# A change to a kernel

A Trainium2 kernel in raw Bass. Each change is traced through the code before it is run; then its result is given, and at the end why.

## The inputs

From the reference program:

~~~python
D_MODEL = 1024
BATCH = 1
SEQ = 256
DEPTH = 2
CHUNK = 64
PLE_DIM = 256
EPS = 1e-6
N_EVEN = (DEPTH + 1) // 2
N_ODD = DEPTH // 2
MIX_WIDTH = D_MODEL
A_HEADS = 8
A_HEAD_DIM = MIX_WIDTH // 2 // A_HEADS
A_WIDTH = A_HEADS * A_HEAD_DIM
GMLP_BLOCK = 128
B_WIDTH = MIX_WIDTH - A_WIDTH
CONV_W = 3
AB_IN = 2 * A_WIDTH + 3 * B_WIDTH
C_HEAD_DIM = 128
C_HEADS = D_MODEL // C_HEAD_DIM
C_WIDTH = C_HEADS * C_HEAD_DIM
D_FF = ((8 * D_MODEL // 3 + 127) // 128) * 128
N_EXPERTS = 8
TOP_K = 2
E_FF = 7 * D_MODEL // 2
kernel_name = "hybrid_gmlp_shortconv_hgrn2_moe_trunk"
_drawn_inputs = setup_inputs
def setup_inputs(seed: int = 0) -> dict:
    key = jax.random.key(seed)
    ks = iter(jax.random.split(key, 32))
    f32 = jnp.float32
    def nrm(shape, scale):
        return jax.random.normal(next(ks), shape, f32) * scale
    return {
        "x": nrm((BATCH, SEQ, D_MODEL), 1.0),
        "p": nrm((DEPTH, BATCH, SEQ, PLE_DIM), 1.0),
        "norm_g": 1.0 + nrm((DEPTH, 4, D_MODEL), 0.1),
        "w_in_ab": nrm((N_EVEN, D_MODEL, AB_IN), D_MODEL ** -0.5),
        "a_ln_g": 1.0 + nrm((N_EVEN, A_WIDTH), 0.1),
        "a_ln_b": nrm((N_EVEN, A_WIDTH), 0.1),
        "a_ws": nrm((N_EVEN, A_HEADS, GMLP_BLOCK, GMLP_BLOCK), GMLP_BLOCK ** -0.5),
        "a_bs": 1.0 + nrm((N_EVEN, A_HEADS, GMLP_BLOCK), 0.1),
        "b_conv": nrm((N_EVEN, CONV_W, B_WIDTH), CONV_W ** -0.5),
        "w_out_ab": nrm((N_EVEN, MIX_WIDTH, D_MODEL), MIX_WIDTH ** -0.5),
        "ffn_w_gu": nrm((N_EVEN, D_MODEL, 2 * D_FF), D_MODEL ** -0.5),
        "ffn_w_down": nrm((N_EVEN, D_FF, D_MODEL), D_FF ** -0.5),
        "w_in_c": nrm((N_ODD, D_MODEL, 4 * C_WIDTH), D_MODEL ** -0.5),
        "lb_param": nrm((DEPTH, C_WIDTH), 0.5),
        "c_onorm_g": 1.0 + nrm((N_ODD, C_WIDTH), 0.1),
        "w_out_c": nrm((N_ODD, C_WIDTH, D_MODEL), C_WIDTH ** -0.5),
        "w_router": nrm((N_ODD, D_MODEL, N_EXPERTS), D_MODEL ** -0.5),
        "b_router": nrm((N_ODD, N_EXPERTS), 0.01),
        "e_w_gu": nrm((N_ODD, N_EXPERTS, D_MODEL, 2 * E_FF), D_MODEL ** -0.5),
        "e_w_down": nrm((N_ODD, N_EXPERTS, E_FF, D_MODEL), E_FF ** -0.5),
        "ple_w_proj": nrm((DEPTH, PLE_DIM, D_MODEL), PLE_DIM ** -0.5),
        "ple_w_gate": nrm((DEPTH, D_MODEL, D_MODEL), D_MODEL ** -0.5),
    }
def setup_inputs(seed=0):
    import zlib
    import numpy as np
    out = dict(_drawn_inputs(seed))
    spreads = {}
    factors = {}
    for name, (base, spread) in spreads.items():
        noise = np.random.default_rng([zlib.crc32(name.encode()), seed]).standard_normal(out[name].shape)
        drawn = base * np.exp(spread * noise) if base else spread * noise
        out[name] = __import__('jax').numpy.asarray(drawn.astype(out[name].dtype))
    for name, factor in factors.items():
        out[name] = (out[name] * factor).astype(out[name].dtype)
    return out
~~~

## The kernel

This version passes the check below. Parts that the changes do not touch are left out, as marked.

~~~python
from contextlib import ExitStack
import concourse.bass as bass
from concourse import mybir
ALU = mybir.AluOpType
ACT = mybir.ActivationFunctionType
AXX = mybir.AxisListType.X
F32 = mybir.dt.float32
F32R = mybir.dt.float32r
BF16 = mybir.dt.bfloat16
I32 = mybir.dt.int32
U8 = mybir.dt.uint8
P = 128
# ... lines 13 to 16 left out
N = 512
EPS = 1e-6
V_N00, V_N02, V_N10, V_N12, V_LB0, V_LB1, V_ABS, V_CONV, V_ON, V_COLS = 0, 8, 16, 24, 32, 40, 48, 56, 68, 76
def trunk(nc, x_d, pT_d, columns_d, norm_g, w_in_ab, a_ln_g, a_ln_b, wsT_d, w_out_ab, ffn_w_gu,
# ... lines 21 to 23 left out
    T = SEQ // P
    KT = D // P
    HK = KT // 2
    FF = ffn_w_down.shape[1]
    FB = FF // 256
    E = e_w_down.shape[1]
    EF = e_w_down.shape[2]
    EU = EF // N
    ITEM = 6 * EU
# ... lines 33 to 43 left out
    G_PLE0 = G_FFN + 3 * FB
# ... lines 45 to 48 left out
    with ExitStack() as ctx:
# ... lines 50 to 72 left out
        before = sb("before", [P, P], BF16)
# ... lines 74 to 90 left out
        PS = ctx.enter_context(nc.psum_tensor("PS", [P, 8, N], F32))
# ... lines 92 to 107 left out
        PAIRS = (FB - 3) // 2 - 1
# ... lines 109 to 132 left out
        acc = area(0, 2).rearrange("p (t n) -> p t n", t=T)
# ... lines 134 to 158 left out
        hi_done, lo_done, used = sem("hi_done"), sem("lo_done"), sem("used")
# ... lines 160 to 178 left out
        silu_done, h_ready, cur_step = sem("silu_done"), sem("h_ready"), sem("cur_step")
# ... lines 180 to 196 left out
        ye_act, sc_done, acc_done = sem("ye_act"), sem("scattered"), sem("acc_done")
# ... lines 198 to 240 left out
        def _(sp):
# ... lines 242 to 268 left out
            with sp.Fori(0, (FB - 1) // 2) as it:
# ... lines 270 to 272 left out
            load_down(G_PLE0 - 1, FB - 1)
# ... lines 274 to 303 left out
            def load_item(i, e, following):
                with sp.Fori(0, EU - 1) as u:
                    unit_gu(G_MOE + 4, e, u + 1, i * EU + u)
                    unit_down(G_MOE + 8, e, u, i * EU + u)
                if following is not None:
                    unit_gu(G_MOE + ITEM - 2, following, 0, i * EU)
                    unit_down(G_MOE + ITEM + 2, e, EU - 1, i * EU)
                else:
                    unit_down(G_MOE + ITEM - 2, e, EU - 1, i * EU)
# ... lines 313 to 336 left out
        def _(pool):
# ... lines 338 to 427 left out
            pool.dma_start(acc, ybuf[0:SEQ, :].rearrange("(t p) n -> p t n", p=P)).then_inc(y_loaded, 16)
            pool.dma_start(xn[:, :, :], ybuf[SEQ:ROWS, :].rearrange("(t p) n -> p t n", p=P)).then_inc(y_loaded, 16)
            pool.wait_ge(used, last_item * (EU * 2 * RING) + (2 * (G_MOE + ITEM - 4)))
# ... lines 431 to 435 left out
        def _(pe):
# ... lines 437 to 442 left out
            def part(g, s, t, pair, h, first, last):
                for j in (2 * s, 2 * s + 1):
                    r = slice(j * N, (j + 1) * N)
                    tok = slice(t * P, (t + 1) * P)
                    m = split_matmul(PS[:, banks_of[pair][t], :], xT_hi[:, HK * h + j, tok], xT_lo[:, HK * h + j, tok],
                                     w_hi[:, g % RING, r], w_lo[:, g % RING, r],
                                     first and j == 0, last and j == HK - 1)
                return m
            def half_granule(g, pair, h, first, last, turns=0):
                for s in range(2):
                    pe.wait_ge(lo_done, turns * 2 * RING + (2 * g + s + 1))
                    for t in range(T):
                        m = part(g, s, t, pair, h, first, last)
                    m.then_inc(used, 1)
            def seg(g, pair, h, t, first, last, ready=None, closing=False, turns=0):
                if ready is not None:
                    pe.wait_ge(xT_ready, 2 * (ready + t) + h + 1)
                for s in range(2):
                    if t == 0:
                        pe.wait_ge(lo_done, turns * 2 * RING + (2 * g + s + 1))
                    m = part(g, s, t, pair, h, first, last)
# ... lines 464 to 468 left out
            def tile_by_tile(granules, ready, turn=(), closing=False, turns=0):
                for t in range(T):
                    for g, pair, h, first, last in granules:
                        if g == granules[-1][0] and t < len(turn):
                            turn[t]()
                        seg(g, pair, h, t, first, last, ready, closing and last, turns)
# ... lines 475 to 548 left out
            def ffn_turn(n, b):
                pe.wait_ge(h_ready, n)
# ... lines 551 to 607 left out
            pe.wait_ge(hT_ready, FB - 1)
            down_half(G_FFN + 13, 0, PAIRS)
            ffn_turn(FB, 4)
            down_half(G_FFN + 13, 1, PAIRS)
            ffn_last(G_PLE0 - 1, FB)
# ... lines 613 to 821 left out
            def turned_tokens(b, block=he):
                if b < 3:
                    return [block[:, b * P + a:b * P + a + 32] for a in range(0, CAP, 32)]
                return [block[:, k * P + CAP:(k + 1) * P] for k in range(3)]
            def down_round(g, j, r, c, start, stop, block=he):
                return strips(4 + c, turned_tokens(2 * j + r, block), raw_part(g + j, r)[:, c * N:(c + 1) * N], start, stop)
            def wide_round(g, j, r, start):
                tokens, w = turned_tokens(2 * j + r), raw_part(g + j, r)
                def bank4(k):
                    return pe.matmul(PS[32 * k:32 * (k + 1), 4, :], tokens[k], w[:, 0:N], start=start, stop=True,
                                     skip_group_check=True)
                def bank5(k):
                    return pe.matmul(PS[32 * k:32 * (k + 1), 5, 0:N // 2], tokens[k], w[:, N:N + N // 2], start=start,
                                     stop=True, skip_group_check=True)
                def rest(k):
                    c = k % 2 * (N // 2)
                    return pe.matmul(PS[CAP:P, 4 + k // 2, c:c + N // 2], tokens[k], w[:, N + N // 2:2 * N],
                                     start=start and k != 1, stop=True, skip_group_check=True)
                rest(0)
                bank4(0)
                bank5(1)
                rest(1)
                bank4(1)
                bank5(2)
                rest(2)
                bank5(0)
                return bank4(2)
            def unit_down(g, n, turns, first=False):
                pe.wait_ge(hT_ready, n)
                for j in range(2):
                    for r in range(2):
                        landed(g + j, r, turns)
                        m = wide_round(g, j, r, first and j == 0 and r == 0)
                        m.then_inc(used, 1)
            def unit_down_last(g, n, turns, first=False):
                pe.wait_ge(hT_ready, n)
                for j in range(2):
                    for r in range(2):
                        landed(g + j, r, turns)
                        for c in range(2):
                            m = down_round(g, j, r, c, first and j == 0 and r == 0, True)
                        m.then_inc(used, 1)
            def last_down(g, n, turns):
                pe.wait_ge(hT_ready, n)
                for j, r, c in ((0, 0, 0), (0, 0, 1), (0, 1, 0), (0, 1, 1), (1, 0, 0), (1, 1, 0), (1, 0, 1), (1, 1, 1)):
                    if c == 0:
                        landed(g + j, r, turns)
                    m = down_round(g, j, r, c, False, j == 1 and r == 1, he_last)
                    if c == 1:
                        m.then_inc(used, 1)
                    elif j == 1 and r == 1:
                        m.then_inc(y_half, 1)
            def item(i, last, first=False):
                if first:
                    pe.wait_ge(silu_done, FB + 1)
                    unit_gu(G_MOE + 4, 0, (0,))
                else:
                    pe.wait_ge(h_ready, i * EU + (FB + 1))
                    unit_gu(G_MOE + 4, i * EU, (0,))
                if last:
                    turn_sel()
                else:
                    pe.wait_ge(sel_ready, i + 3)
                    turn_rows()
                if first:
                    pe.wait_ge(h_ready, FB + 1)
                unit_gu(G_MOE + 4, i * EU, (1,))
                pe.wait_ge(y_evac, i + 1)
                down = unit_down_last if last else unit_down
                down(G_MOE + 8, i * EU + (FB + 1), i * EU, True)
                with pe.Fori(1, EU - 1 if last else EU) as u:
                    pe.wait_ge(go_act, i * EU + u)
                    pe.wait_ge(go_dve, i * EU + u)
                    pe.wait_ge(h_ready, i * EU + u + (FB + 1))
                    unit_gu(G_MOE + 4, i * EU + u)
                    down(G_MOE + 8, i * EU + u + (FB + 1), i * EU + u)
                if last:
                    pe.wait_ge(pT_ready, 2)
                    proj_half(1, G_MOE, 0, 0, (0, 2))
                    pe.wait_ge(selT_ready, 1)
                    last_down(G_MOE + ITEM - 2, i * EU + (FB + EU), i * EU)
            warm(3)
            pe.wait_ge(xn_ready, T)
            pe.wait_ge(sel_ready, 1)
            for quarter in range(4):
                gather(quarter)
            unit_gu(G_MOE, 0, (0,), True)
            pe.wait_ge(sel_ready, 2)
            turn_rows()
            unit_gu(G_MOE, 0, (1,))
            item(0, False, True)
            pe.wait_ge(table_ready, 1)
            last_item = pe.value_load(itab[0:1, 0:1], min_val=E - 1, max_val=ITEMS - 1)
            with pe.Fori(1, last_item) as i:
                item(i, False)
            item(last_item, True)
            def scatter(t, c):
                pe.matmul(PS[:, (4, 1)[t] + c, :], selT[0:CAP, t, :], ye[0:CAP, c * N:(c + 1) * N], start=True, stop=True,
                          skip_group_check=True).then_inc(sc_done, 1)
            for c in range(2):
                pe.wait_ge(ye_act, c + 1)
                pe.wait_ge(ye_rest, c + 1)
                scatter(0, c)
            proj_half(1, G_MOE, 1, 0, (0, 2))
            for c in range(2):
                scatter(1, c)
            turn_x(4, 0, True)
            hold(6, 0)
            for t in range(T):
                for j in range(4):
                    if t == 0 and j == 2:
                        turn_x(4, 1, True)
                    seg(G_MOE + 1 + j, OUT_FINAL + j // 2, j % 2, t, j % 2 == 0, j % 2 == 1, 5 * T, j % 2 == 1)
        @block.scalar
        def _(act):
            def hi(g, turns=0):
                for s in range(2):
                    part = slice(s * HW, (s + 1) * HW)
                    if g >= RING:
                        act.wait_ge(used, turns * 2 * RING + (2 * (g - RING) + s + 1))
                    act.wait_ge(raw_full[raw_slot(g)][s], raw_count(g, turns))
                    act.activation(w_hi[:, g % RING, part], raw_part(g, s), ACT.Copy).then_inc(hi_done, 1)
            def product(g, turns=0):
                act.wait_ge(used, turns * 2 * RING + 2 * g)
            def his(a, b):
                for g in range(a, b):
                    hi(g)
            def xT_half(t, n, v, b, final=False):
                act.wait_ge(xT_psum, 2 * T * n + 2 * t + b + 1)
                if v is None:
                    act.activation(xT_hi[:, HK * b:HK * (b + 1), t * P:(t + 1) * P],
                                   PS[:, tile_bank(t, final) + b, :].rearrange("p (k c) -> p k c", k=HK),
                                   ACT.Copy).then_inc(xT_act, 1)
                    return
                for j in range(HK):
                    kt, src = HK * b + j, PS[:, tile_bank(t, final) + b, j * P:(j + 1) * P]
                    m = act.activation(xT_hi[:, kt, t * P:(t + 1) * P], src, ACT.Copy,
                                       scale=vcol[:, v + kt:v + kt + 1])
                m.then_inc(xT_act, 1)
            def xT(t, n, v, final=False):
                for b in range(2):
                    xT_half(t, n, v, b, final)
            def square_y(t, c, src):
                act.activation(junk[:, t * D + c * N:t * D + (c + 1) * N], src, ACT.Square, scale=ROOT,
                               accum_out=ss[:, 2 * c + t:2 * c + t + 1]).then_inc(y_squared, 1)
            def square_psum(t, c):
                square_y(t, c, PS[:, 4 + 2 * t + c, :])
            def square_x(t):
                act.activation(junk[:, t * D:(t + 1) * D], x[:, t, :], ACT.Square, scale=ROOT,
                               accum_out=ss[:, 4 + t:5 + t]).then_inc(ss_ready, 1)
            def square_half(t, c):
                act.wait_ge(x_ready, x_count(3, t, c))
                act.activation(junk[:, t * D + c * N:t * D + (c + 1) * N], x[:, t, c * N:(c + 1) * N], ACT.Square, scale=ROOT,
                               accum_out=ss[:, 2 * c + t:2 * c + t + 1]).then_inc(ss_ready, 1)
            def by_tile(dst, src, func, n, signal):
                act.wait_ge(rstd_ready, T * n + T)
# ... lines 978 to 1066 left out
            hT(FB - 1, 2)
            ffn_block(1, PAIRS)
            act.wait_ge(hT_psum, FB)
            act.activation(hT_last[0], PS[:, 0, :].rearrange("p (k c) -> p k c", k=HK), ACT.Copy).then_inc(hT_act, 1)
            def pT(n):
                act.wait_ge(p_full, 16 * n)
                act.activation(pT_split[n - 1][0], pT_in.rearrange("p (k c) -> p k c", c=P), ACT.Copy).then_inc(pT_act, 1)
# ... lines 1074 to 1076 left out
            pT(1)
# ... lines 1078 to 1152 left out
                act.wait_ge(qk_ready, 9)
                act.wait_ge(o_done, t + 1)
                act.activation(osq[t], PS[:, o_bank(t):o_bank(t) + 2, :].rearrange("p b n -> p (b n)"),
                               ACT.Square).then_inc(o_sq, 1)
            for t in range(T):
                if t == 0:
                    act.wait_ge(gate_half, 1)
                else:
                    product(G_INC + 16)
                act.activation(gg[:, t, N:D], PS[:, 2 + t, :], ACT.Silu, scale=rstd(2, t)).then_inc(g_evac, 1)
                if t == 0:
                    hi(71)
                    act.wait_ge(onorm_full, 16)
                    xT(0, 4, V_ON)
            xT(1, 4, V_ON)
            def x_columns(t):
                act.wait_ge(xT_psum, 2 * T * 5 + 2 * t + 2)
                act.activation(x_cols[:, t, HK:KT, :],
                               PS[:, tile_bank(t, False) + 1, :].rearrange("p (k c) -> p k c", k=HK), ACT.Copy).then_inc(columns_by_act, 1)
            def scale_x(t):
                act.wait_ge(rstd_ready, 3 * T + t + 1)
                act.activation(xn[:, t, :], x[:, t, :], ACT.Copy, scale=rstd(3, t)).then_inc(xn_ready, 1)
            for c in range(2):
                act.wait_ge(y_half, Y_OUTC + c + 1)
                square_psum(0, c)
            square_half(0, 0)
            square_half(0, 1)
            x_columns(0)
            for c in range(2):
                product(G_OUTC + 2 + 2 * c)
                square_psum(1, c)
            scale_x(0)
            square_half(1, 0)
            square_half(1, 1)
            x_columns(1)
            scale_x(1)
            for quarter in (0, 2):
                act.wait_ge(gat_done, quarter + 1)
                for k in (2 * quarter, 2 * quarter + 1):
                    m = act.activation(xe[:, k, :], PS[:, GATHERED[quarter], (k % 2) * P:(k % 2) * P + CAP], ACT.Copy,
                                       scale=vcol[:, V_N12 + k:V_N12 + k + 1])
                m.then_inc(xg_act, 1)
            act.wait_ge(lg_max, 1)
            act.activation(rt[:, 2 * E:4 * E], rt[:, 4 * E:6 * E], ACT.Exp).then_inc(lg_exp, 1)
            def xg(n):
                act.wait_ge(rows_turned, n)
                for k in range(HK):
                    m = act.activation(xe[:, k, :], xg_turned[:, k, :], ACT.Copy,
                                       scale=vcol[:, V_N12 + k:V_N12 + k + 1])
                m.then_inc(go_act, 1)
            def unit_silu():
                act.activation(sg[:, 0:MAIN], PS[:, 0, 0:MAIN], ACT.Silu).then_inc(silu_done, 1)
            def hi_last(j):
                for s in range(2):
                    part = slice(s * HW, (s + 1) * HW)
                    act.activation(w_hi[:, j, part], last_raw[:, j, part], ACT.Copy).then_inc(hi_done, 1)
            act.activation(wr[:, 0, 0:1], ones[:, 0:1], ACT.Silu)
            def output(g, turns):
                product(g, turns)
                banks = PS[:, 4:6, :].rearrange("p b n -> p (b n)")
                act.activation(yo[0:CAP, 0:768], banks[0:CAP, 0:768], ACT.Copy)
                for k in range(3):
                    m = act.activation(yo[32 * k:32 * (k + 1), 768:D], banks[CAP:P, 256 * k:256 * (k + 1)], ACT.Copy)
                m.then_inc(y_evac, 1)
            def item(i, last, first=False):
                product(G_MOE + 2, i * EU)
                unit_silu()
                if not first:
                    act.sem_inc(go_act, 1)
                    act.wait_ge(rows_written, i * 16)
                output(G_MOE + 4, i * EU)
                if last:
                    act.wait_ge(tsel_psum, 1)
                    act.activation(selT[0:CAP, :, :], PS[0:CAP, 3, 0:T * P].rearrange("p (t c) -> p t c", t=T),
                                   ACT.Copy).then_inc(selT_ready, 1)
# ... lines 1228 to 1235 stand in the diff
                        act.sem_inc(go_act, 1)
                if last:
# ... lines 1238 to 1243 stand in the diff
                    for t in range(T):
                        act.activation(acc[:, t, :], acc[:, t, :], ACT.Copy, scale=by_rank[:, 0, t:t + 1]).then_inc(acc_scaled, 1)
                else:
                    with act.Fori(0, EU - 2) as u:
                        unit(u, False)
                unit(EU - 2, None if last else True)
            item(0, False, True)
            act.wait_ge(table_ready, 1)
            last_item = act.value_load(itab[0:1, 0:1], min_val=E - 1, max_val=ITEMS - 1)
            with act.Fori(1, last_item) as i:
                item(i, False)
            item(last_item, True)
            ended = last_item * EU + EU
            for c in range(2):
                if c == 0:
                    act.wait_ge(y_half, Y_MOE + 1)
                else:
                    product(G_MOE, ended)
                act.activation(ye[0:CAP, c * N:c * N + MAIN], PS[0:CAP, 4 + c, 0:MAIN], ACT.Copy).then_inc(ye_act, 1)
            def square_acc(t):
                for c in range(2):
                    act.wait_ge(acc_done, T + 2 * t + c + 1)
                    square_y(t, c, acc[:, t, c * N:(c + 1) * N])
            square_acc(0)
            xT_half(0, 6, None, 0, True)
            product(G_MOE + 1, ended)
            xT_half(0, 6, None, 1, True)
            square_acc(1)
            for c in range(2):
                act.wait_ge(y_half, Y_PLE1 + c + 1)
                gate(0, c, True)
                if c == 0:
                    xT(1, 6, None, True)
            for c in range(2):
                product(G_MOE + 3 + 2 * c, ended)
                gate(1, c, True)
        @block.vector
        def _(dve):
            count = [0]
            def emit(ins):
                count[0] += 1
                ins.then_inc(dve_step, 1)
            def settle():
                dve.wait_ge(dve_step, count[0])
            def step(ins):
                emit(ins)
                settle()
            def lo_half(g, s, turns=0):
                part = slice(s * HW, (s + 1) * HW)
                dve.wait_ge(hi_done, turns * 2 * RING + (2 * g + s + 1))
                dve.tensor_tensor(w_lo[:, g % RING, part], raw_part(g, s), w_hi[:, g % RING, part].bitcast(F32),
                                  ALU.subtract).then_inc(lo_done, 1)
            def lo(g, turns=0):
                for s in range(2):
                    lo_half(g, s, turns)
            def los(a, b):
                for g in range(a, b):
                    lo(g)
            def seed(y, v):
                return dve.tensor_scalar(y.bitcast(I32), v.bitcast(I32), -0.5, float(0x5F3759DF), ALU.mult, ALU.add)
            def rsqrt(c0, c1):
                v, y, a = (nr[:, k, c0:c1] for k in range(3))
                step(seed(y, v))
                for _ in range(3):
                    step(dve.tensor_tensor(a, y, y, ALU.mult))
                    step(dve.scalar_tensor_tensor(out=a, in0=a, scalar=-0.5, in1=v, op0=ALU.mult, op1=ALU.mult))
                    step(dve.scalar_tensor_tensor(out=y, in0=a, scalar=1.5, in1=y, op0=ALU.add, op1=ALU.mult))
            def norm_x(n, t):
                dve.wait_ge(ss_ready, T * n + t + 1)
                dve.tensor_scalar(mean("x", n, t), ss[:, 4 + t:5 + t], EPS, None, ALU.add).then_inc(mean_ready, 1)
            def norm_halves(t):
                dve.wait_ge(ss_ready, 3 * T + 2 * t + 2)
                dve.tensor_scalar(mean("x", 3, t), ss[:, t:t + 1], ss[:, T + t:T + t + 1], EPS, ALU.add,
                                  ALU.add).then_inc(mean_ready, 1)
            def weigh_y(t, c, gains, src):
                dve.wait_ge(gain_full, 16 * {1: 1, 2: 2, 4: 3, 5: 4}[gains])
                m = dve.tensor_tensor(yx[:, t, c, :] if gains == 5 else yg[t][:, c, :], src, gain[:, c * N:(c + 1) * N], ALU.mult)
                emit(m)
                if t == T - 1 and c == 1 and gains < 5:
                    settle()
                    dve.sem_inc(gain_free, 1)
# ... lines 1325 to 1334 stand in the diff
                    xc = x[:, t, c * N:(c + 1) * N]
                    dve.scalar_tensor_tensor(out=xc, in0=yx[:, t, c, :] if stage == 4 else yg[t][:, c, :], scalar=y_rstd(t), in1=xc,
                                             op0=ALU.mult, op1=ALU.add).then_inc(x_ready, 1)
            def xT_half(t, n, v, b, final=False):
                dve.wait_ge(xT_act, 2 * T * (5 if final else n) + 2 * t + b + 1)
                if v is None:
                    part = (slice(None), slice(HK * b, HK * (b + 1)), slice(t * P, (t + 1) * P))
                    dve.tensor_tensor(xT_lo[part], PS[:, tile_bank(t, final) + b, :].rearrange("p (k c) -> p k c", k=HK),
                                      xT_hi[part].bitcast(F32), ALU.subtract).then_inc(xT_ready, 1)
                    return
                for j in range(HK):
                    kt, src = HK * b + j, PS[:, tile_bank(t, final) + b, j * P:(j + 1) * P]
                    dst, up = xT_lo[:, kt, t * P:(t + 1) * P], xT_hi[:, kt, t * P:(t + 1) * P].bitcast(F32)
                    m = dve.scalar_tensor_tensor(out=dst, in0=src, scalar=vcol[:, v + kt:v + kt + 1],
                                                 in1=up, op0=ALU.mult, op1=ALU.subtract)
                m.then_inc(xT_ready, 1)
            def xT(t, n, v, final=False):
                for b in range(2):
                    xT_half(t, n, v, b, final)
            dve.memset(cT[:, :, 0:2], 0.0)
            dve.wait_ge(columns_full, 16)
            xT(0, 0, V_N00)
            los(0, 3)
            xT(1, 0, V_N00)
            lo(3)
            norm_x(0, 0)
            norm_x(0, 1)
            l0, l1 = vcol[:, V_LB0:V_LB0 + 8], vcol[:, V_LB1:V_LB1 + 8]
            step(dve.tensor_tensor(lbc[:, 0, :], l0, l1, ALU.max))
            step(dve.tensor_tensor(lbc[:, 2, :], l0, lbc[:, 0, :], ALU.subtract))
            step(dve.tensor_tensor(lbc[:, 3, :], l1, lbc[:, 0, :], ALU.subtract))
            dve.sem_inc(exp_ask, 1)
            dve.wait_ge(seg_in, 2)
            ii, ir, cmp = iota_c[:, :].bitcast(I32), rt[:, 0:P].bitcast(I32), rt[:, P:2 * P]
            xr_ = rt[:, 2 * P:3 * P].bitcast(I32)
            step(dve.tensor_copy(marks[:, 0:1], ir[:, 0:1]))
            for k in range(3):
                emit(dve.tensor_scalar(marks[:, k + 1:k + 2], marks[:, 0:1], (0.0, float(P), float(ROWS))[k],
                                       None, ALU.add))
            step(dve.tensor_tensor(xr_, ii, ir, ALU.bitwise_xor))
            step(dve.tensor_tensor(cmp, ii, ir, ALU.is_gt))
            step(dve.tensor_copy(rt[:, 0:P], xr_))
            step(dve.tensor_tensor(cmp, cmp, rt[:, 0:P], ALU.mult))
            for lv in range(7):
                dve.tensor_scalar(seg[:, lv, :], cmp, float(2 ** lv), None, ALU.is_ge)
            step(dve.tensor_copy(rt[:, 0:P], ii))
            step(dve.tensor_copy(iota_c[:, :], rt[:, 0:P]))
            emit(dve.tensor_copy(ident16[:, :], ident[:, :]))
            dve.wait_ge(exp_done, 1)
            step(dve.tensor_tensor(lbc[:, 2, :], lbc[:, 0, :], lbc[:, 1, :], ALU.add))
            step(dve.reciprocal(lbc[:, 3, :], lbc[:, 2, :]))
            step(dve.tensor_tensor(lbc[:, 0, :], lbc[:, 0, :], lbc[:, 3, :], ALU.mult))
            step(dve.tensor_tensor(lbc[:, 1, :], lbc[:, 1, :], lbc[:, 3, :], ALU.mult))
            step(dve.tensor_tensor(lbc[:, 2, :], lbc[:, 0, :], lbc[:, 1, :], ALU.add))
            step(dve.tensor_tensor(lbc[:, 0, :], lbc[:, 2, :], lbc[:, 0, :], ALU.subtract))
            step(dve.tensor_scalar(lbc[:, 1, :], lbc[:, 0, :], -1.0, 1.0, ALU.mult, ALU.add))
            los(4, 8)
            dve.wait_ge(ws_full, 16)
            dve.memset(wsT[64:P, :, 0:64], 0.0).then_inc(s_wsE, 1)
            heads = "p t (h d) -> p (t h) d"
            AG = T * AH
            m1, m2 = rt[:, 0:AG], rt[:, AG:2 * AG]
            dve.wait_ge(v_gelu, 1)
            vh, ch, qh = av.rearrange(heads, h=AH), vc.rearrange(heads, h=AH), sq.rearrange(heads, h=AH)
            step(dve.tensor_reduce(m1, vh, AXX, ALU.add))
            step(dve.tensor_scalar(m1, m1, 1.0 / AD, None, ALU.mult))
            step(dve.tensor_tensor(ch, vh, m1.unsqueeze(2).broadcast_to([P, AG, AD]), ALU.subtract))
            lo(8)
            dve.wait_ge(xb_ready, 1)
            dve.wait_ge(used, 2 * (G_AB + 6))
            for t in range(T):
                m = dve.scalar_tensor_tensor(out=xb[:, t, :], in0=PS[:, 4 + t, :], scalar=rstd(0, t), in1=xb[:, t, :],
                                             op0=ALU.mult, op1=ALU.mult)
            m.then_inc(c_ready, 1)
            step(dve.tensor_tensor(qh, ch, ch, ALU.mult))
            step(dve.tensor_reduce(m2, qh, AXX, ALU.add))
# ... lines 1411 to 1455 left out
            stats_y(0, 0)
# ... lines 1457 to 1462 left out
            stats_y(0, 1)
# ... lines 1464 to 1470 left out
            def hidden(n, b):
# ... lines 1472 to 1476 left out
                m.then_inc(h_ready, 1)
# ... lines 1478 to 1501 left out
            hT(FB - 1, 2)
            ffn_block(1, PAIRS)
            dve.wait_ge(hT_act, FB)
            dve.tensor_tensor(hT_last[1], PS[:, 0, :].rearrange("p (k c) -> p k c", k=HK), hT_last[0].bitcast(F32),
                              ALU.subtract).then_inc(hT_ready, 1)
            def pT(n):
                dve.wait_ge(pT_act, n)
                up, low = pT_split[n - 1]
                dve.tensor_tensor(low, pT_in.rearrange("p (k c) -> p k c", c=P), up.bitcast(F32),
                                  ALU.subtract).then_inc(pT_ready, 1)
# ... lines 1512 to 1519 left out
            pT(1)
# ... lines 1521 to 1523 left out
            stats_y(1, 0)
# ... lines 1525 to 1530 left out
            stats_y(1, 1)
# ... lines 1532 to 1570 left out
            def meet_diagonal():
# ... lines 1572 to 1576 left out
                settle()
# ... lines 1578 to 1646 left out
            stats_y(2, 0)
# ... lines 1648 to 1655 left out
            stats_y(2, 1)
# ... lines 1657 to 1666 left out
            settle()
# ... lines 1668 to 1673 left out
            settle()
# ... lines 1675 to 1696 left out
            settle()
# ... lines 1698 to 1735 left out
            def unit_hidden(n):
                dve.wait_ge(silu_done, n)
                dve.wait_ge(hT_ready, n - 1)
                dve.tensor_tensor(hh[:, 0:MAIN], sg[:, 0:MAIN], PS[:, 1, 0:MAIN], ALU.mult).then_inc(h_ready, 1)
            def unit_turn(n, finished=None, block=he):
                dve.wait_ge(h_ready, n)
                if finished is not None:
# ... lines 1743 to 1758 left out
                step(dve.reciprocal(mx, mx))
                step(dve.tensor_tensor(gates.rearrange(tE, t=T), ex.rearrange(tE, t=T), mx.unsqueeze(2).broadcast_to([P, T, E]),
                                       ALU.mult))
                step(dve.tensor_copy(tab[1][:, :, 1:E + 1], gates.rearrange(tE, t=T)))
                head = rt[:, 368:368 + 2 + XTRA]
                whiches = [rt[:, a:a + XTRA * E].rearrange("p (j e) -> p j e", j=XTRA) for a in (192, 128)]
                which = whiches[0]
                named = moved_at[:, 0:XTRA * E].rearrange("p (j e) -> p j e", j=XTRA)
                moved = moved_at[:, 0:XTRA * T * E].rearrange("p (j t e) -> p j t e", j=XTRA, t=T)
                ordinal = [rt[:, 112 + k * XTRA:112 + (k + 1) * XTRA] for k in range(2)]
                every = [P, XTRA, T, E]
                for k in range(2):
                    step(dve.tensor_tensor(pair, later, by_col(overs[k]), ALU.mult))
                    step(dve.tensor_reduce(places[k], pair, AXX, ALU.add))
                    step(dve.tensor_reduce(head[:, k:k + 1], overs[k], AXX, ALU.add))
                step(dve.tensor_scalar(places[1], places[1], head[:, 0:1], None, ALU.add))
                step(dve.tensor_scalar(head[:, 0:1], head[:, 0:1], head[:, 1:2], float(E - 1), ALU.add, ALU.add))
                emit(dve.memset(head[:, 1:2], float(E - 1)))
                for k in range(2):
                    step(dve.tensor_tensor(whiches[k], places[k].unsqueeze(1).broadcast_to([P, XTRA, E]),
                                           iota_c[:, 0:XTRA].unsqueeze(2).broadcast_to([P, XTRA, E]), ALU.is_equal))
                    step(dve.tensor_tensor(whiches[k], whiches[k], overs[k].unsqueeze(1).broadcast_to([P, XTRA, E]), ALU.mult))
                    step(dve.tensor_reduce(ordinal[k], whiches[k], AXX, ALU.add))
                step(dve.scalar_tensor_tensor(out=ordinal[0], in0=ordinal[1], scalar=2.0, in1=ordinal[0], op0=ALU.mult,
                                              op1=ALU.add))
                step(dve.tensor_scalar(ordinal[0], ordinal[0], float(CAP), None, ALU.mult))
                step(dve.tensor_tensor(which, whiches[0], whiches[1], ALU.add))
                step(dve.tensor_tensor(named, which, iota_c[:, 0:E].unsqueeze(1).broadcast_to([P, XTRA, E]), ALU.mult))
                step(dve.tensor_reduce(head[:, 2:2 + XTRA], named, AXX, ALU.add))
                further, further_rank = (v[:, :, E + 1:E + 1 + XTRA] for v in (row, row_rank))
                for v, extra in ((slot.rearrange(tE, t=T), tab[0][:, :, E + 1:E + 1 + XTRA]),
                                 (gates.rearrange(tE, t=T), tab[1][:, :, E + 1:E + 1 + XTRA]), (rows, further),
                                 (row_ranks, further_rank)):
                    step(dve.tensor_tensor(moved, v.unsqueeze(1).broadcast_to(every),
                                           which.unsqueeze(2).broadcast_to(every), ALU.mult))
                    step(dve.tensor_reduce(extra.rearrange("p t j -> p j t"), moved, AXX, ALU.add))
                passed = ordinal[0].unsqueeze(1).broadcast_to([P, T, XTRA])
                emit(dve.tensor_tensor(further, further, passed, ALU.add))
                step(dve.tensor_tensor(tab[0][:, :, E + 1:E + 1 + XTRA], tab[0][:, :, E + 1:E + 1 + XTRA], passed,
                                       ALU.subtract))
                dve.tensor_copy(itab[0:1, 0:2 + XTRA], head[0:1, :]).then_inc(table_ready, 1)
            def rank_gates(last_item):
                dve.wait_ge(rows_psum, last_item + 1)
                dve.wait_ge(dst_ready, last_item + 1)
                emit(dve.tensor_copy(cur[:, 0, :].unsqueeze(2), tab[1][:, :, bass.ds(last_item + 1, 1)]))
                step(dve.tensor_tensor(part_gate, gates, rank, ALU.mult))
                step(dve.tensor_reduce(by_rank[:, 1, :], part_gate.rearrange(tE, t=T), AXX, ALU.add))
                step(dve.tensor_tensor(part_gate, gates, part_gate, ALU.subtract))
                step(dve.tensor_reduce(by_rank[:, 0, :], part_gate.rearrange(tE, t=T), AXX, ALU.add))
                dve.sem_inc(rank_ready, 1)
            def add_rows():
                for t in range(T):
                    dve.wait_ge(acc_scaled, t + 1)
                    dve.scalar_tensor_tensor(out=acc[:, t, :], in0=xn[:, t, :], scalar=by_rank[:, 1, t:t + 1],
                                             in1=acc[:, t, :], op0=ALU.mult, op1=ALU.add).then_inc(acc_done, 1)
                dve.wait_ge(acc_done, T)
            def next_rows(i):
                dve.wait_ge(rows_psum, i + 1)
                dve.wait_ge(dst_ready, i + 1)
                dve.tensor_scalar(held[0:CAP, :], PS[0:CAP, 3, 0:1], marks[0:CAP, 3:4], None, ALU.add).then_inc(rows_held, 1)
                select(i + 2)
                dve.wait_ge(cur_step, i + 2)
                compare()
            def item(i, last):
                if not last:
                    dve.wait_ge(rows_psum, i + 2)
                    dve.tensor_scalar(origin[0:CAP, :], PS[0:CAP, 3, 1:2], float(SEQ), None, ALU.add).then_inc(src_ready, 1)
                def unit(u, end):
                    unit_hidden(i * EU + u + (FB + 2))
                    if end:
                        xg(i + 1)
                    else:
                        dve.sem_inc(go_dve, 1)
                    if end:
                        dve.wait_ge(rows_held, i + 1)
                        dve.wait_ge(rows_written, i * 16 + 16)
# ... lines 1835 to 1841 stand in the diff
                    rank_gates(i)
# ... lines 1843 to 1848 stand in the diff
                    with dve.Fori(0, EU - 2) as u:
                        unit(u, False)
                    turn_xg(i + 1)
                unit(EU - 2, None if last else True)
                if not last:
                    unit_hidden(i * EU + EU + (FB + 1))
                    dve.sem_inc(go_dve, 1)
            def last_turn(i):
                unit_turn(i * EU + (FB + 1), (i * EU - 1) * (2 * RING) + 2 * (G_MOE + 10))
            dve.wait_ge(used, 2 * (G_MOE + 4))
            unit_hidden(FB + 1)
            next_rows(0)
            unit_turn(FB + 1)
            tables()
            item(0, False)
            dve.wait_ge(table_ready, 1)
            last_item = dve.value_load(itab[0:1, 0:1], min_val=E - 1, max_val=ITEMS - 1)
            with dve.Fori(1, last_item) as i:
                next_rows(i)
                last_turn(i)
                item(i, False)
            last_turn(last_item)
            item(last_item, True)
            ended = last_item * EU + EU
            for c in range(2):
                if c == 0:
                    dve.wait_ge(y_half, Y_MOE + 1)
                else:
                    dve.wait_ge(used, ended * 2 * RING + 2 * G_MOE)
                for k in range(3):
                    m = dve.tensor_copy(ye[32 * k:32 * (k + 1), c * N + MAIN:(c + 1) * N], PS[CAP:P, 4 + c, k * P:(k + 1) * P])
                m.then_inc(ye_rest, 1)
            def add_acc(t):
                for c in range(2):
                    dve.wait_ge(sc_done, 2 * t + c + 1)
# ... lines 1884 to 1901 stand in the diff
            embed_half(1, 0, 1)
            embed(1, 1)
_INS = ["x", "p", "norm_g", "w_in_ab", "a_ln_g", "a_ln_b", "a_ws", "a_bs", "b_conv", "w_out_ab", "ffn_w_gu",
        "ffn_w_down", "w_in_c", "lb_param", "c_onorm_g", "w_out_c", "w_router", "b_router", "e_w_gu", "e_w_down",
        "ple_w_proj", "ple_w_gate"]
_LAID_OUT = ["x", "pT", "columns", "norm_g", "w_in_ab", "a_ln_g", "a_ln_b", "a_wsT", "w_out_ab", "ffn_w_gu",
             "ffn_w_down", "w_in_c", "c_onorm_g", "w_out_c", "w_router", "b_router", "e_w_gu", "e_w_down",
             "ple_w_proj", "ple_w_gate"]
def granules(w, sides=1, columns=512):
    n, rows, m = w.shape
    w = w.reshape(n, 2, 4, P, sides, m // sides // columns, columns)
    w = w.transpose(0, 5, 1, 3, 2, 4, 6)
    return w.reshape(n, 2 * m // sides // columns, P, 4 * sides * columns)
def expert_granules(w):
    n, rows, m = w.shape
    w = w.reshape(n, 2, 4, P, 2, m // 1024, 512)
    w = w.transpose(0, 5, 4, 1, 3, 2, 6)
    return w.reshape(n, 4 * (m // 1024), P, GW)
def kernel(**inputs):
    import numpy as _np
    import concourse.bacc as _bacc
    from concourse import mybir as _mybir
    from concourse.bass_utils import run_bass_kernel_spmd as _run
    data = {name: _np.asarray(inputs[name]) for name in _INS}
    for name in ("w_in_ab", "w_out_ab", "w_in_c", "w_out_c", "ple_w_gate"):
        data[name] = granules(data[name]).reshape(-1, P, GW)
    data["ffn_w_gu"] = granules(data["ffn_w_gu"], 2, 256).reshape(-1, P, GW)
    data["e_w_gu"] = expert_granules(data["e_w_gu"][0])
    data["columns"] = _np.concatenate([data["norm_g"][:, ::2].reshape(-1, P), data["lb_param"].reshape(-1, P),
                                       data["a_bs"].reshape(-1, P), data["b_conv"].reshape(-1, P)]).T
    data["a_wsT"] = data["a_ws"][0].transpose(2, 0, 1)
    data["pT"] = data["p"][:, 0].reshape(2, -1, P, 2).transpose(0, 2, 3, 1).reshape(2, P, -1)
    data["w_router"] = data["w_router"][0].reshape(-1, P, data["w_router"].shape[2]).transpose(1, 0, 2)
    nc = _bacc.Bacc("TRN2", target_bir_lowering=False, num_devices=1)
    arrays, args = {}, []
    for name in _LAID_OUT:
        a = _np.ascontiguousarray(data[name])
        arrays[f"in_{name}"] = a
        args.append(nc.dram_tensor(f"in_{name}", a.shape, _mybir.dt.from_np(a.dtype), kind="ExternalInput").ap())
    out = nc.dram_tensor("out_0", inputs["x"].shape, _mybir.dt.float32, kind="ExternalOutput").ap()
    trunk(nc, *args, out)
    r = _run(nc, [arrays], core_ids=[0])
    return r.results[0]["out_0"]
~~~

## The check

Each version is built for the chip and then run in the instruction-level simulator with its race detector on. The run must end, and the outputs must be finite and agree with the reference within bounds. A version can fail by a data race, a semaphore race, a deadlock, NaN or inf, wrong values, a read of memory that it has not written, or a refusal by the build. The simulator fills memory that was never written with NaN and refuses most reads of bytes that still belong to an earlier tile.

## Change 1, to the kernel above

~~~diff
--- before.py
+++ after.py
@@ -1228,8 +1228,6 @@
                 def unit(u, end):
                     product(G_MOE + 8, i * EU + u)
                     unit_silu()
-                    if last and end is None:
-                        pT(2)
                     if end:
                         xg(i + 1)
                     else:
@@ -1238,6 +1236,8 @@
                     act.wait_ge(last_landed, 16 * 5)
                     for u in range(EU - 2):
                         unit(u, False)
+                        if u == 0:
+                            pT(2)
                         hi_last(u)
                     act.wait_ge(rank_ready, 1)
                     act.wait_ge(y_loaded, 32)
@@ -1325,10 +1325,12 @@
             def weigh_psum(t, c, gains):
                 dve.wait_ge(y_squared, 2 * T * {1: 0, 2: 1, 4: 2}[gains] + 2 * t + c + 1)
                 weigh_y(t, c, gains, PS[:, 4 + 2 * t + c, :])
-            def stats_y(k, t):
+            def stats_y(k, t, meanwhile=None):
                 dve.wait_ge(y_squared, 2 * T * k + 2 * t + 2)
                 dve.tensor_scalar(mean("y", k, t), ss[:, t:t + 1], ss[:, T + t:T + t + 1], EPS, ALU.add,
                                   ALU.add).then_inc(mean_ready, 1)
+                if meanwhile is not None:
+                    meanwhile()
                 dve.wait_ge(y_rstd_ready, T * k + t + 1)
             def add_y(stage, t):
                 for c in range(2):
@@ -1835,7 +1837,6 @@
                         dve.tensor_copy(dst[0:CAP, :], held[0:CAP, :]).then_inc(dst_ready, 1)
                     if last and end is None:
                         unit_turn(i * EU + u + (FB + 2), None, he_last)
-                        pT(2)
                     else:
                         unit_turn(i * EU + u + (FB + 2), (i * EU + u) * (2 * RING) + 2 * (G_MOE + 10))
                 if last:
@@ -1843,6 +1844,8 @@
                 if last:
                     for u in range(EU - 2):
                         unit(u, False)
+                        if u == 0:
+                            pT(2)
                         lo_last(u)
                     add_rows()
                 else:
@@ -1884,18 +1887,19 @@
                     part = acc[:, t, c * N:(c + 1) * N]
                     dve.scalar_tensor_tensor(out=part, in0=PS[:, (4, 1)[t] + c, :], scalar=cur[:, 0, t:t + 1], in1=part,
                                              op0=ALU.mult, op1=ALU.add).then_inc(acc_done, 1)
-            def weigh_acc(t):
-                for c in range(2):
-                    dve.wait_ge(acc_done, T + 2 * t + c + 1)
-                    weigh_y(t, c, 5, acc[:, t, c * N:(c + 1) * N])
+            def weigh_acc(t, c):
+                dve.wait_ge(acc_done, T + 2 * t + c + 1)
+                weigh_y(t, c, 5, acc[:, t, c * N:(c + 1) * N])
             add_acc(0)
-            weigh_acc(0)
-            stats_y(3, 0)
+            weigh_acc(0, 0)
+            stats_y(3, 0, lambda: weigh_acc(0, 1))
+            settle()
             add_y(4, 0)
             add_acc(1)
             xT(0, 6, None, True)
-            weigh_acc(1)
-            stats_y(3, 1)
+            weigh_acc(1, 0)
+            stats_y(3, 1, lambda: weigh_acc(1, 1))
+            settle()
             add_y(4, 1)
             embed_half(1, 0, 0)
             xT(1, 6, None, True)
~~~

### Trace

1. Hunks in order.
   - ACT `unit`: loses `pT(2)` under `last and end is None`. Touches `pT_in`, `pT_split[1][0]`, `p_full`, `pT_act`.
   - ACT `item`, last branch: gains `if u == 0: pT(2)` between `unit(0, False)` and `hi_last(0)`.
   - DVE `stats_y`: gains a `meanwhile` callback between the mean and the wait on `y_rstd_ready`.
   - DVE `unit`: loses `pT(2)` after `unit_turn(..., he_last)`. Touches `pT_split[1][1]`, `pT_ready`.
   - DVE `item`, last branch: gains `if u == 0: pT(2)` before `lo_last(0)`.
   - DVE tail: `weigh_acc(t, c)` does one half. The second half runs inside `stats_y`, followed by `settle()`. Touches `yx`, `acc`, `gain`, `dve_step`.

2. How many times does `pT(2)` run? EU = 3584 / 512 = 7, so `for u in range(EU - 2)` is a Python loop with u = 0..4. The branch fires once per engine, and only where `last` holds, in `item(last_item, True)`. The old call ran once too, in `unit(EU - 2, None)`, which is unit 5. The totals stay at `pT_act` = 2, and `pT_ready` still reaches the 2 that PE waits for in `pe.wait_ge(pT_ready, 2)`.

3. Can the earlier ACT placement close a cycle of waits on the printed lines? ACT runs `unit(0, False)`: `product(G_MOE + 8, i * EU)`, then the silu, then `act.sem_inc(go_act, 1)`. Only then does `act.wait_ge(p_full, 32)` come. PE needs `go_act` at i*EU+1 for its trip u = 1. That has been given, since item's own pre-loop increment and unit 0's both precede the wait. DVE gives `go_dve` inside `unit(0, False)`, then turns the hidden block, then waits for `pT_act` = 2. ACT's `pT(2)` depends on no DVE step after that point, so between ACT, DVE and PE there is no cycle.

4. What of `p_full` = 32? It is raised by a load whose issue is in a left-out part. Before the change ACT waited for it after `product(G_MOE + 8, i * EU + 5)`, a `used` target of 12*(i*EU) + 60 + 2*(G_MOE + 8) = 12*i*EU + 2*(G_MOE + 38), with 2*RING = 12 per unit (six granules, as ITEM = 6 * EU indicates). The pool has a wait on the same number: `last_item * (EU * 2 * RING) + (2 * (G_MOE + ITEM - 4))`, with ITEM - 4 = 38. What the pool does after it, lines 431 to 435, is not printed. If it loaded the second `p` there, ACT would stall in unit 0 before PE could pass that count, and all would hang. The printed lines neither say so nor rule it out. This remains the open risk.

5. Do the bytes of `pT_split[1]` belong to something else during units 1 to 5? Its allocation is not printed. Printed accesses in that window include: `sg`, `hh`, `he` and `he_last`, `w_hi[:, j]` and `last_raw` in `hi_last`, `acc` in the scaling, `xn` and `acc` in `add_rows`, and PE's `xe` and raw weights. An overlay on `xe` or `xn` would turn the earlier write into a race. No printed name shows such an overlay, so this cannot be decided from these lines.

6. Inside `pT(2)` itself: ACT reads `pT_in` after `p_full`, writes the high half and increments `pT_act`. DVE waits for `pT_act` 2, subtracts and writes the low half with `pT_ready`. The cross-engine read is covered by `dve.wait_ge(pT_act, n)`, and all operands have the same shapes and dtypes as in `pT(1)`. Neighbours change only in order: `hi_last(0)` writes slot 0 of `w_hi` and follows `pT(2)`. The names used by the two calls do not meet on the printed lines.

7. The tail, t = 0. `add_acc(0)` raises `acc_done` from T = 2 to 4. `weigh_acc(0, 0)` waits for T + 0 + 0 + 1 = 3 and writes `yx[:, 0, 0, :]`. `stats_y(3, 0)` waits for `y_squared` 2*2*3 + 2 = 14, which ACT's `square_acc(0)` raises from the same `acc_done` marks. ACT does not need the weighed half, so nothing blocks. The mean is written and `mean_ready` incremented. The callback then waits for `acc_done` 4, already given, and writes `yx[:, 0, 1, :]`.

8. Does `add_y(4, 0)` read `yx` safely? Earlier, both weighings preceded the mean, and the reply `y_rstd_ready` came after the mean's increment. Now the second half is issued after the mean, so `y_rstd_ready` says nothing of it. The Trainium skill, on the Vector engine, states that a same-engine read after write is not made safe by the pipeline drain and wants a semaphore. That makes the added `settle()` decisive: `weigh_y` calls `emit(m)`, which raises `dve_step`, and `settle()` waits for the full `count[0]`. Both halves are covered by it.

9. Is `count[0]` still exact after the dynamic loops? An `emit` inside `dve.Fori` would be counted once but executed many times, leaving the wait too weak. The printed loop bodies, `next_rows`, `last_turn`, `unit_hidden` and `unit_turn`, use their own semaphores; parts of `unit_turn`, `select`, `compare` and `xg` are not printed. `rank_gates`, after the loop, already orders `part_gate` between dependent steps by the same counter: a count exceeded by surplus loop increments would leave those writes and reads unordered. The version before passes the race detector with them, so the counter agrees there, and nothing after it in the tail is in a loop.

10. t = 1: `weigh_acc(1, 0)` waits for `acc_done` 5 and the callback for 6, both raised by `add_acc(1)`. `stats_y(3, 1)` waits for `y_squared` 16. In `weigh_y` the branch with `gain_free` needs `gains < 5`, so it is skipped for 5 and no release is moved. `settle()` again covers both halves before `add_y(4, 1)`.

11. Moved reads and writes around the callback: `weigh_y` reads `acc` and `gain`, writes `yx`. ACT's `square_acc` also reads `acc`; these two readers of SBUF, one on ACT and one on DVE, need no order. Nothing printed writes `acc` for that tile after `add_acc(t)`. The mean reads `ss` columns of tile t, which the callback does not touch. The other callers, such as `stats_y(0, 0)`, take `meanwhile=None` and are unchanged.

12. Operands and build rules: `weigh_acc` keeps the same `tensor_tensor` on SBUF tiles starting at partition 0, and the ACT copies are the same as before. There is no new allocation and no new semaphore. The lambdas fix t and c as literals, so there is no late binding.

13. Weighing. The arithmetic is unchanged, so values should agree. The riskiest visible access is `add_y` reading `yx[:, t, 1, :]`, now issued after the mean; the added `settle()` closes it. What remains open rests on unseen lines: the source of `p_full` 32 (a hang if it lies behind the pool's `used` wait) and the bytes under `pT_split[1]` (a race if shared with a live buffer). The hang would be met first. No printed line establishes either, so the forecast is a pass with clear doubt.

Verdict before the run: it passes the check (chance of passing: 62 in 100).

### Result

The version failed with a data race.

~~~text
PsumBankConflict: PSUM bank conflict (core 0): PE WRITE(PS) and the earlier Activation READ(PS) both use PSUM bank 0, partitions 0-31, and nothing orders them: the earlier instruction is Activation instruction #467 and engine PE is only synchronized with Activation instructions through #462.
Prior Instruction I-6169 : ACT Activation wait:S[used]>=R[Activation_tmp_6166] out=[dt.float32@junk_set:[[1024, 128], [1, 384]]] in=[dt.float32@PS_set:[[4096, 128], [1, 384]], 0, 1, 0] func=ActivationFunctionType.Silu  update:S[silu_done]++1
Current Instruction I-5046 :  PE Matmult wait:S[lo_done]>=145 out=[dt.float32@PS_set:[[4096, 128], [1, 512]]] in=[dt.float32r@w_hi_set:[[12288, 128], [1, 512]], dt.float32r@xT_hi_set+1024:[[2048, 128], [1, 128]]] start_tensor_calc=True stop_tensor_calc=False tile_size=(128, 128) tile_position=(0, 0) 
~~~

## Trying a fix

PE's write to PSUM bank 0 is unordered against ACT's Silu read. The Silu's 384 columns and register-held `used` wait fit `unit_silu()` after `product(...)` in `unit(EU - 2, None)`. PE's `lo_done` 145 is 2*72 + 1, so g = 72, likely G_MOE in `proj_half(1, G_MOE, 0, 0, (0, 2))`. Its guard `pe.wait_ge(pT_ready, 2)` used to follow that Silu, because both `pT(2)` calls stood in unit 5; moving them under `u == 0` released it after unit 0. A repair can order PE after the final Silu. DVE raises `h_ready` to i*EU + FB + 7, which is i*EU + FB + EU, after waiting for that `silu_done` count and reading bank 1. Waiting for `h_ready` covers both reads and keeps the early `pT(2)`; waiting for `silu_done` would leave out DVE's read.

~~~diff
--- before.py
+++ after.py
@@ -898,4 +898,5 @@
                 if last:
                     pe.wait_ge(pT_ready, 2)
+                    pe.wait_ge(h_ready, i * EU + (FB + EU))
                     proj_half(1, G_MOE, 0, 0, (0, 2))
                     pe.wait_ge(selT_ready, 1)
~~~

PE now starts the projection only after DVE's last `unit_hidden`, hence after the last Silu and the bank 1 read. The count is reachable: the earlier `pT_ready` guard stood behind the same hidden step, so the new wait asks for less than the passing version did and adds no cycle. What remains is a second dependence on the old `pT(2)` position, or an overlay under `pT_split[1]` in left-out lines. A pass is likely. Chance of passing: 85 in 100.

The patched version passed the check.

The run confirms that the added `h_ready` wait closes the reported conflict and that nothing hidden behind it fails; the patched version was not run on a chip. The patch cures the fault and keeps the early `pT(2)` and the reordered tail. It gives up the overlap of the projection with the last Silu and bank 1 read, which the old guard did not allow either. That `proj_half` writes bank 0 and that `G_MOE` is 72 rest on left-out lines.

## Why change 1 failed

The rule comes from the code and is confirmed by the message: a wait orders only what precedes the matching increment. Before the change, DVE raised `pT_ready` to 2 after `unit_hidden` of the same unit, so the count also meant that the silu had ended. A chip is exposed too: the Trainium skill's PSUM page gives a TensorE write and a ScalarE read of one bank and quadrant at the same time as `PSUM_COLLISION` with wrong data, and a write that lands before the read destroys the silu's input.

The trace in hindsight. Step 2 stopped short: "`pT_ready` still reaches the 2 that PE waits for" is true. It checked that the count is reached and not what the wait used to guarantee. Step 3 asked only about cycles, and step 6 held that "Neighbours change only in order". No step asked what follows `pe.wait_ge(pT_ready, 2)`, or compared the removed DVE line, which stood after `unit_hidden`, with its new place at u = 0.

Step 5 looked for overlays in SBUF and never at PSUM. Step 13 was therefore false in calling the `yx` read the riskiest visible access and in resting what remained open on unseen lines alone: the order that the old place gave PE could be seen to go from the printed ones.

Step 9 argued the count only indirectly, from "The version before passes"; its conclusion held, for the patched version keeps the same `settle()` calls and shows no race there. Step 4's arithmetic is right, but its hang did not happen; the patched version keeps the same early `pT(2)` and neither hangs nor shows step 5's race.

To carry over. When a producer's increment is moved earlier, find every wait on that semaphore and list what the old position also ordered, especially PSUM banks that the waiting engine writes next while ScalarE or VectorE may still read them.
